# A change to a kernel

A Trainium2 kernel in Tile for eight cores. Each change is traced through the code before it is run; then its result is given, and at the end why.

## The inputs

From the reference program:

~~~python
D_MODEL = 1024
BATCH = 1
SEQ = 512
DEPTH = 2
N_A_LAYERS = DEPTH // 2
N_B_LAYERS = DEPTH - N_A_LAYERS
GDN_HEADS = 8
GDN_DK = 128
GDN_DV = 128
GDN_QK_WIDTH = GDN_HEADS * GDN_DK
GDN_V_WIDTH = GDN_HEADS * GDN_DV
GDN_CONV = 4
GDN_CHUNK = 64
GDN_IN_WIDTH = 2 * GDN_QK_WIDTH + 2 * GDN_V_WIDTH + 2 * GDN_HEADS
FOX_HEADS = 16
FOX_HD = 64
FOX_WIDTH = FOX_HEADS * FOX_HD
FOX_QBLOCK = 128
KV_WIDTH = 2 * FOX_WIDTH + FOX_HEADS
D_FF = int(math.ceil(8 * D_MODEL / 3 / 256) * 256)
RMS_EPS = 1e-6
kernel_name = "yoco_gdn_fox_hybrid"
_drawn_inputs = setup_float32
def setup_float32(seed: int = 0) -> dict:
    key = jax.random.key(0)
    ks = jax.random.split(key, 20)
    f32 = jnp.float32
    def w(k, shape, fan_in):
        return jax.random.normal(k, shape, f32) * (fan_in ** -0.5)
    def gain(k, shape):
        return 1.0 + 0.1 * jax.random.normal(k, shape, f32)
    x = jax.random.normal(ks[0], (BATCH, SEQ, D_MODEL), f32)
    a_init = jax.random.uniform(ks[9], (N_A_LAYERS, GDN_HEADS), f32, 1.0, 16.0)
    dt = jnp.exp(jax.random.uniform(ks[10], (N_A_LAYERS, GDN_HEADS), f32, math.log(1e-3), math.log(0.1)))
    return {
        "x": x,
        "pre_mix_norm": gain(ks[1], (DEPTH, D_MODEL)),
        "post_mix_norm": gain(ks[2], (DEPTH, D_MODEL)),
        "pre_ffn_norm": gain(ks[3], (DEPTH, D_MODEL)),
        "post_ffn_norm": gain(ks[4], (DEPTH, D_MODEL)),
        "w_ffn_in": w(ks[5], (DEPTH, D_MODEL, 2 * D_FF), D_MODEL),
        "w_ffn_out": w(ks[6], (DEPTH, D_FF, D_MODEL), D_FF),
        "gdn_w_in": w(ks[7], (N_A_LAYERS, D_MODEL, GDN_IN_WIDTH), D_MODEL),
        "gdn_conv": w(ks[8], (N_A_LAYERS, GDN_CONV, 2 * GDN_QK_WIDTH + GDN_V_WIDTH), GDN_CONV),
        "gdn_a_log": jnp.log(a_init),
        "gdn_dt_bias": dt + jnp.log(-jnp.expm1(-dt)),
        "gdn_out_norm": gain(ks[11], (N_A_LAYERS, GDN_DV)),
        "gdn_w_out": w(ks[12], (N_A_LAYERS, GDN_V_WIDTH, D_MODEL), GDN_V_WIDTH),
        "kv_norm": gain(ks[13], (D_MODEL,)),
        "w_kv": w(ks[14], (D_MODEL, KV_WIDTH), D_MODEL),
        "b_forget": 2.0 + 0.5 * jax.random.normal(ks[15], (FOX_HEADS,), f32),
        "fox_w_q": w(ks[16], (N_B_LAYERS, D_MODEL, FOX_WIDTH), D_MODEL),
        "fox_w_o": w(ks[17], (N_B_LAYERS, FOX_WIDTH, D_MODEL), FOX_WIDTH),
    }
def setup_float32(seed=0):
    import zlib
    import numpy as np
    out = dict(_drawn_inputs(seed))
    spreads = {}
    factors = {}
    for name, (base, spread) in spreads.items():
        noise = np.random.default_rng([zlib.crc32(name.encode()), seed]).standard_normal(out[name].shape)
        drawn = base * np.exp(spread * noise) if base else spread * noise
        out[name] = __import__('jax').numpy.asarray(drawn.astype(out[name].dtype))
    for name, factor in factors.items():
        out[name] = (out[name] * factor).astype(out[name].dtype)
    return out
def setup_inputs():
    return {k: jnp.asarray(v).astype(jnp.bfloat16) for k, v in setup_float32(0).items()}
~~~

## The kernel

This version passes the check below. Parts that the changes do not touch are left out, as marked.

~~~python
import math
import ml_dtypes
import numpy as np
import concourse.bass as bass
from concourse import mybir
CORES = [list(range(8))]
ALU = mybir.AluOpType
DepClass = mybir.DependencyClass
ACTF = mybir.ActivationFunctionType
AX = mybir.AxisListType.X
BF = mybir.dt.bfloat16
F32 = mybir.dt.float32
EPS = 1e-6
NEG = -1e30
LEVELS = [1, 2, 4, 8, 16, 32, 64]
FT = [(0, 128), (128, 128), (256, 96)]
def input_shard_spec():
    eight = ("core_a", "core_b", "hbm")
    return {
        "w_ffn_out": (None, eight, None),
        "gdn_a_log": (None, eight),
        "gdn_dt_bias": (None, eight),
        "b_forget": (eight,),
    }
def _constants():
    a = np.arange(128)[:, None]
    b = np.arange(128)[None, :]
    cols = [np.where(b > a, -NEG, 0.0), np.where(a > b, NEG, 0.0)]
    for s in LEVELS:
        n = np.arange(64)[None, :] // s
        cols.append(np.where((a // (2 * s) == n) & ((a // s) % 2 == 1), -1.0, 0.0))
    cols.append(np.where(a == 2 * np.arange(64)[None, :], -1.0, 0.0))
    cols.append((a <= b) * 1.0)
    return np.eye(128).astype(ml_dtypes.bfloat16), np.concatenate(cols, axis=1).astype(ml_dtypes.bfloat16)
def kernel(tc, ins, outs):
    nc = tc.nc
    out = outs[0]
    PE, V, S, G, Q = nc.tensor, nc.vector, nc.scalar, nc.gpsimd, nc.sync
# ... lines 39 to 41 left out
    NB = cb_np.shape[1]
    with tc.sbuf_pool(name="sb", bufs=1) as pool, tc.sbuf_pool(name="wk", bufs=2) as work, tc.sbuf_pool(name="one", bufs=1) as one, tc.psum_pool(name="pa", bufs=4) as pa, tc.psum_pool(name="pb", bufs=4) as pb:
        def sb(name, shape, dt=BF):
            return pool.tile(shape, dt, name=name)
        def wk(tag, shape, dt=BF):
            return work.tile(shape, dt, name=tag, tag=tag)
        turn = [0]
        def bank(which=None, bf=False):
            if which is None:
                which = turn[0]
                turn[0] ^= 1
            shape, dt = ([128, 1024], BF) if bf else ([128, 512], F32)
            return (pb.tile(shape, dt, name="psb", tag="psb") if which else pa.tile(shape, dt, name="psa", tag="psa"))
        def bankb(which=None):
            return bank(which, True)
        xs = wk("hg", [128, 4, 1024])
# ... lines 58 to 61 left out
        ident = identt[:]
# ... lines 63 to 67 left out
        def load_w(j):
            Q.dma_start(out=wqkvz[:, :, j * 128:(j + 1) * 128], in_=win[:, :, bass.ds(pid * 128 + j * 1024, 128)])
# ... lines 70 to 83 left out
        maskB = cb[:, 128:256]
# ... lines 85 to 97 left out
        wout = one.tile([128, 8, 1024], BF, name="wout", tag="wo")
# ... lines 99 to 120 left out
        def order(after, before, cls=DepClass.NoSync):
            tc.add_manual_dep(after.ins, before.ins.name, mybir.DependencyInfo(cls, mybir.DependencyReason.DATA), reason="order")
        acts, tables = [], []
        def act(*a, **kw):
            i = S.activation(*a, **kw)
            if tables:
                order(i, tables[-1])
            acts.append(i)
            return i
        def table(name):
            t = S.preload_act_table_set(name)
            for i in acts:
                order(t, i)
            if tables:
                order(t, tables[-1])
            acts.clear()
            tables.append(t)
        LNEXP, SILU = "natural_log_exp_and_others", "silu_and_others"
# ... lines 139 to 142 left out
        eps = epst[:, 0:1]
        onesb_t = sb("onesb", [128, 128])
        V.memset(onesb_t[:], 1.0)
        onesb = onesb_t[:]
# ... lines 147 to 152 left out
        def nbc(i):
            return normf[:, i * 8:i * 8 + 8].unsqueeze(2).to_broadcast([128, 8, 64])
        PRE_MIX, POST_MIX, PRE_FFN, POST_FFN, KVN = 0, 2, 4, 6, 8
        def v3(t):
            return t[:].rearrange("p (k t) -> p k t", k=8)
        def ch(i):
            return slice(i * 128, (i + 1) * 128)
        def all_gather(dst, src, pattern="R p k t -> S p k (R t)"):
            with tc.collective(replica_groups=CORES, shared_outs=[dst], sems=1) as cc:
                (s,) = cc.sems
                inc = cc.remote_dma_broadcast_einops(dst, src, remote_sem=s, repeat=pattern)
                cc.wait_inc(s, inc, acquire=[dst])
        def all_to_all(dst, src):
            with tc.collective(replica_groups=CORES, shared_outs=[dst], sems=1) as cc:
                (s,) = cc.sems
                inc = cc.remote_dma_broadcast_einops(dst, src, remote_sem=s, rearrange="R p S f -> S p R f")
                cc.wait_inc(s, inc, acquire=[dst])
        def tok3(ap):
            return ap.rearrange("p (r t) -> p r t", r=8)
        def half(t, s, which):
            return t.rearrange("p (n two s) -> p n two s", two=2, s=s)[:, :, which, :]
        def ns(ap, s):
            return ap.rearrange("p (n s) -> p n s", s=s)
        def bc128(c):
            return c.to_broadcast([128, 128])
        def colb(c):
            return c.unsqueeze(2).to_broadcast([128, 4, 128])
        zz = sb("zz", [128, 512])
# ... lines 181 to 185 left out
        def warm(n):
            for _ in range(n):
                w_ = bank(1)
                PE.matmul(w_[:], zz[:, 0:128], zz[:], start=True, stop=True)
        manual = tc.manual_schedule(engines={mybir.EngineType.PE, mybir.EngineType.Activation, mybir.EngineType.DVE})
        manual.__enter__()
        junk = [one.tile([128, 512], BF, name="junk%d" % i, tag="fs%d" % (3 + i)) for i in range(2)]
        hA = wk("hg", [128, 8, 512])
        ssx = sb("ssx", [128, 4, 4], F32)
        identft = sb("identf", [128, 128], F32)
        identf = identft[:]
        V.tensor_copy(identf, ident)
        T = [sb("T%d" % i, [128, 256]) for i in range(2)]
        X = [sb("X%d" % i, [128, 256]) for i in range(2)]
        for i in range(2):
            for t in (T, X):
                G.tensor_copy(t[i][:].rearrange("p (i c) -> p i c", i=2), ident.unsqueeze(1).to_broadcast([128, 2, 128]))
        def stats_a(b):
            act(junk[0][:], xs[:, b, 0:512], ACTF.Square, accum_out=ssx[:, 0, b:b + 1])
        def stats_v(b, i=1):
            c_ = slice(512 * i, 512 * i + 512)
            V.tensor_tensor_reduce(junk[1][:], xs[:, b, c_], xs[:, b, c_], 1.0, 0.0, ALU.mult, ALU.add, ssx[:, i, b:b + 1])
        def stats(b):
            stats_a(b)
            stats_v(b)
        def evac_v(hf, tps):
            for k in range(4):
                V.tensor_scalar(hA[:, k, hf * 256:hf * 256 + 256], tps[0][:, k * 256:k * 256 + 256], normf[:, k:k + 1], None, ALU.mult)
        def evac_a(hf, tps):
            for k in range(4, 8):
                act(hA[:, k, hf * 256:hf * 256 + 256], tps[1][:, (k - 4) * 256:(k - 3) * 256], ACTF.Copy, scale=normf[:, k:k + 1])
        warm(5)
        tps0 = [bankb(0) for _ in range(2)]
        tps1 = [bankb(0) for _ in range(2)]
        def xpose_b(b, tps):
            for k in range(8):
                c0 = (k % 4) * 256 + (b % 2) * 128
                PE.transpose(tps[k // 4][:, c0:c0 + 128], xs[:, b, ch(k)], ident)
        rr = ssx[:, 2, :]
        def rscale(hf):
            h_ = slice(2 * hf, 2 * hf + 2)
            V.tensor_tensor(rr[:, h_], ssx[:, 0, h_], ssx[:, 1, h_], ALU.add)
        def rexp(hf):
            h_ = slice(2 * hf, 2 * hf + 2)
            act(rr[:, h_], rr[:, h_], ACTF.Ln, bias=eps, scale=1.0 / 1024)
            act(rr[:, h_], rr[:, h_], ACTF.Exp, scale=-0.5)
        def rrow(hf):
            p_ = bank(1)
            for i in range(2):
                PE.matmul(p_[:, ch(i)], bc128(rr[:, 2 * hf + i:2 * hf + i + 1]), identf, start=True, stop=True)
            return p_
        rsb = sb("rsb", [128, 512], F32)
        hs = [slice(0, 256), slice(256, 512)]
        xpose_b(0, tps0)
        stats(0)
        nps = bankb(1)
        PE.transpose(nps[:, 0:16], rows[0:16, :], ident[0:16, 0:16])
        V.tensor_copy(normf[:, 0:16], nps[:, 0:16])
        xpose_b(1, tps0)
# ... lines 245 to 253 left out
        stats_v(2, 0)
        act(rsb[:, hs[0]], rs0[:, 0:256], ACTF.Copy)
        cps_ = bankb(1)
        PE.transpose(cps_[:, 0:13], rowc[0:13, :], ident[0:13, 0:13])
        ctf = sb("ctf", [128, 13], F32)
        act(ctf[:], cps_[:, 0:13], ACTF.Copy)
        evac_a(1, tps1)
        kps = [bank(0), bank(0)]
        def kproj(hf):
            for k in range(8):
                PE.matmul(kps[hf][:, 0:256], wqkvz[:, k, ch(1)], hA[:, k, hs[hf]], start=(k == 0), stop=(k == 7))
        ba = bank(1)
        def bamm(js):
            for j in js:
                for k in range(8):
                    PE.matmul(ba[:, 2 * j:2 * j + 2], hA[:, k, ch(j)], wba[:, k, :], start=(k == 0), stop=(k == 7))
        kproj(0)
        bamm((0, 1))
        onf = ctf[:, 12:13]
        cdiag = sb("cdiag", [128, 12, 128])
        for j in (4, 5, 6, 7, 8, 9, 10, 11):
            G.tensor_scalar(cdiag[:, j, :], ident, ctf[:, j:j + 1], None, ALU.mult)
        trif = sb("trif", [128, 128], F32)
        G.tensor_copy(trif[:], trib)
        tri = trif[:]
        for j in (0, 1, 2, 3):
            G.tensor_scalar(cdiag[:, j, :], ident, ctf[:, j:j + 1], None, ALU.mult)
        V.tensor_tensor(cpad[:, 1, 3:259], kps[0][:, 0:256], rsb[:, hs[0]], ALU.mult)
        stats_v(2, 1)
        stats(3)
# ... lines 284 to 288 left out
        V.tensor_copy(gsf[:, 0:2], gsc[:])
        act(gsf[:, 2:3], gsf[:, 0:1], ACTF.Exp)
        nega, dtb = gsf[:, 2:3], gsf[:, 1:2]
        bav = ba[:, 0:8].rearrange("p (j c) -> p c j", c=2)
# ... lines 293 to 295 left out
        spb, spa = sm[:, 2, :], sm[:, 3, :]
        g, lnb, beta, nG, eG, ekd, egl, be, Gc, Gb = [sm[:, i, :] for i in range(6, 16)]
        sg_ = {}
        def conv(j, which):
            p_ = bank(which)
            for i in range(4):
                PE.matmul(p_[:], cdiag[:, 4 * j + i, :], cpad[:, j, i:i + 512], start=(i == 0), stop=(i == 3))
            return p_
        def convh(hf):
            p_ = bank(0)
            for i in range(4):
                PE.matmul(p_[:, 0:256], cdiag[:, 4 + i, :], cpad[:, 1, i + 256 * hf:i + 256 * hf + 256], start=(i == 0), stop=(i == 3))
            return p_
        def sig1(src, n, w=512):
            sg_[n] = (wk("sg_e", [128, 512], F32)[:, 0:w], wk("sg_s", [128, 512])[:, 0:w])
            act(sg_[n][0], src, ACTF.Exp, scale=-1.0)
        def sig2(n):
            act(sg_[n][0], sg_[n][0], ACTF.Ln, bias=1.0)
        def sig3(n):
            act(sg_[n][1], sg_[n][0], ACTF.Exp, scale=-1.0)
            return sg_[n][1]
        ck = sb("cv1", [128, 512])
        kT = sb("kT", [128, 512])
        sqk = wk("sq", [128, 512])
        rnk = wk("rn", [128, 512])
        lnr = wk("lnr", [128, 512], F32)
        U = sb("U", [128, 512])
        decTb = sb("decTb", [128, 512])
        def kmul(hf, cv):
            V.tensor_tensor(ck[:, hs[hf]], cv[:, 0:256], sg_["k%d" % hf][1], ALU.mult)
            V.tensor_tensor(sqk[:, hs[hf]], ck[:, hs[hf]], ck[:, hs[hf]], ALU.mult)
        def knorm_pe(hf):
            p_ = bank(0)
            PE.matmul(p_[:, 0:256], onesb, sqk[:, hs[hf]], start=True, stop=True)
            return p_
        def knorm(hf, p_):
            act(lnr[:, hs[hf]], p_[:, 0:256], ACTF.Ln, bias=eps)
            act(rnk[:, hs[hf]], lnr[:, hs[hf]], ACTF.Exp, scale=-0.5)
        def kfin(hf):
            V.tensor_tensor(kT[:, hs[hf]], ck[:, hs[hf]], rnk[:, hs[hf]], ALU.mult)
        def kk_pe(hf):
            p_ = bank(0)
            for i in range(2):
                c_ = ch(2 * hf + i)
                PE.matmul(p_[:, ch(i)], kT[:, c_], kT[:, c_], start=True, stop=True)
            return p_
        def u_of(hf, p_):
            V.tensor_tensor(U[:, hs[hf]], p_[:, 0:256], decTb[:, hs[hf]], ALU.mult)
        def grow_pe(src, hf, which):
            p_ = bank(which)
            for i in range(2):
                PE.matmul(p_[:, ch(i)], bc128(src[:, 2 * hf + i:2 * hf + i + 1]), identf, start=True, stop=False)
                PE.matmul(p_[:, ch(i)], ident, maskB, start=False, stop=True)
            return p_
        def dec_of(dst, p_, hf):
            for i in range(2):
                act(dst[:, ch(2 * hf + i)], p_[:, ch(i)], ACTF.Exp, bias=nG[:, 2 * hf + i:2 * hf + i + 1])
        def proj(j, which):
            p_ = bank(which)
            def mms(ks):
                for k in ks:
                    PE.matmul(p_[:], wqkvz[:, k, ch(j)], hA[:, k, :], start=(k == 0), stop=(k == 7))
            return p_, mms
# ... lines 359 to 362 left out
        sig1(cv0[:, 0:256], "k0", 256)
        V.tensor_tensor(vv, bav, rr.unsqueeze(1).to_broadcast([128, 2, 4]), ALU.mult)
        V.tensor_scalar(vv[:, 0, :], vv[:, 0, :], -1.0, None, ALU.mult)
        V.tensor_scalar(vv[:, 1, :], vv[:, 1, :], dtb, None, ALU.add)
        act(sp2, vv, ACTF.Abs)
        act(rsb[:, hs[1]], rs1[:, 0:256], ACTF.Copy)
        act(sp2, sp2, ACTF.Exp, scale=-1.0)
        V.tensor_tensor(cpad[:, 1, 259:515], kps[1][:, 0:256], rsb[:, hs[1]], ALU.mult)
        sig2("k0")
        act(sp2, sp2, ACTF.Ln, bias=1.0)
        sig3("k0")
        V.scalar_tensor_tensor(sp2, vv, 0.0, sp2, ALU.max, ALU.add)
# ... lines 375 to 387 left out
        V.tensor_scalar(nG, gps[:, 0:4], -1.0, None, ALU.mult)
        V.tensor_copy(Gc, gps[:, 0:4])
        gb0 = grow_pe(Gb, 0, 1)
        knorm(0, kn0)
# ... lines 392 to 394 left out
        kmul(1, cv1)
        dec_of(decTb, gb0, 0)
        h = {}
        h["qp"] = proj(0, 1)
# ... lines 399 to 402 left out
        u_of(0, kk0)
        dec_of(decTb, gb1, 1)
        knorm(1, kn1)
        wps = {}
        def stepA_pe(li, j):
            s = LEVELS[li]
            wp = wps[j] = bank(0)
            for i in range(2):
                r_ = half(ident if s == 1 else T[j][:, ch(i)], s, 0)
                PE.matmul(ns(wp[:, i * 64:(i + 1) * 64], s), U[:, ch(2 * j + i)], r_, start=True, stop=True)
        def stepA_dve(li, j):
            s = LEVELS[li]
            wp = wps[j]
            if s == 1:
                w1 = w1s[j] = wk("w1", [128, 128])
                V.tensor_tensor(w1[:].rearrange("p (i c) -> p i c", i=2), wp[:, 0:128].rearrange("p (i c) -> p i c", i=2),
                                lmask[0].unsqueeze(1).to_broadcast([128, 2, 64]), ALU.mult)
                return
            V.tensor_tensor(half(Ws[j][li - 1][:], s, 0).rearrange("p (i n) s -> p i n s", i=2), wp[:, 0:128].rearrange("p (i n s) -> p i n s", i=2, s=s),
                            ns(lmask[li], s).unsqueeze(1).to_broadcast([128, 2, 64 // s, s]), ALU.mult)
        def stepX1(j):
            x1 = wk("x1", [128, 128])
            G.tensor_tensor(x1[:].rearrange("p (i c) -> p i c", i=2), half(U[:, 256 * j:256 * j + 256], 1, 1).rearrange("p (i n) o -> p i (n o)", i=2),
                            m1t.unsqueeze(1).to_broadcast([128, 2, 64]), ALU.mult)
            G.tensor_tensor(half(X[j][:], 1, 1), half(X[j][:], 1, 1), x1[:].unsqueeze(2), ALU.add)
        uts = {}
        def stepB(li, j):
            s = LEVELS[li]
            W, Xj = Ws[j][li - 1], X[j]
            if s != 64:
                uts[j] = bank(0)
                for i in range(2):
                    PE.matmul(ns(uts[j][:, i * 64:(i + 1) * 64], s), Xj[:, ch(i)], half(W[:, ch(i)], s, 0), start=True, stop=True)
            ux = bank(0)
            for i in range(2):
                PE.matmul(ns(ux[:, i * 64:(i + 1) * 64], s), W[:, ch(i)], half(Xj[:, ch(i)], s, 1), start=True, stop=False)
                PE.matmul(ns(ux[:, i * 64:(i + 1) * 64], s), ident, half(Xj[:, ch(i)], s, 1), start=False, stop=True)
            act(half(Xj[:], s, 1), ns(ux[:, 0:128], s), ACTF.Copy)
        def stepT(li, j):
            s = LEVELS[li]
            if s == 1:
                V.tensor_tensor(half(T[j][:], 1, 0), half(T[j][:], 1, 0), w1s[j][:].unsqueeze(2), ALU.add)
            elif s != 64:
                V.tensor_tensor(half(T[j][:], s, 0), half(T[j][:], s, 0), ns(uts[j][:, 0:128], s), ALU.add)
        w1s = {}
        rhs = sb("rhs", [128, 4, 256])
        kd = sb("kd", [128, 4, 128])
        decT = sb("decT", [128, 512])
        eGr = sb("eGr", [128, 512])
        zs = sb("zs", [128, 512])
        gz = sb("gz", [128, 512])
        cq = sb("cv0", [128, 512])
        vT = sb("cv2", [128, 512])
        qT = sb("qT", [128, 512])
        qd = sb("qd", [128, 512])
        aqk = sb("aqk", [128, 512])
        def f_smalls():
            act(eG, gps[:, 0:4], ACTF.Exp)
            act(egl, gps[:, 4:8], ACTF.Exp)
            act(beta, lnb, ACTF.Exp)
            act(ekd, ekd, ACTF.Exp)
            act(be, Gb, ACTF.Exp)
        def f_g3(i):
            def f():
                if i == 0:
                    h["g3"] = bank(1)
                PE.matmul(h["g3"][:, ch(i)], bc128(Gc[:, i:i + 1]), identf, start=True, stop=False)
                PE.matmul(h["g3"][:, ch(i)], ident, maskB, start=False, stop=True)
            return f
        def f_cq(a, b):
            def f():
                if a == 0:
                    h["cq"] = bank(1)
                for i in range(a, b):
                    PE.matmul(h["cq"][:], cdiag[:, i, :], cpad[:, 0, i:i + 512], start=(i == 0), stop=(i == 3))
            return f
        def f_cpv():
            V.tensor_tensor(cpad[:, 2, 3:515], vproj[:], rsb[:], ALU.mult)
        def part(fn, i):
            return lambda: fn(ch(i))
        def f_g2alloc():
            h["g2"] = bank(1)
        def f_grow2(a, b):
            def f():
                for i in range(a, b):
                    PE.matmul(h["g2"][:, ch(i)], bc128(Gc[:, i:i + 1]), identf, start=True, stop=True)
            return f
        def f_eGr():
            act(eGr[:], h["g2"][:], ACTF.Exp)
        def f_dec(hf):
            return lambda: dec_of(decT, h["g3"][:, hs[hf]], hf)
        def f_qmul(s_):
            V.tensor_tensor(cq[:, s_], h["cq"][:, s_], sg_["q"][1][:, s_], ALU.mult)
        def f_sqq():
            h["sqq"] = wk("sq", [128, 512])
            V.tensor_tensor(h["sqq"][:], cq[:], cq[:], ALU.mult)
        def f_qn():
            h["qn"] = bank(1)
            PE.matmul(h["qn"][:], onesb, h["sqq"][:], start=True, stop=True)
        def f_qln():
            h["lnq"] = wk("lnr", [128, 512], F32)
            act(h["lnq"][:], h["qn"][:], ACTF.Ln, bias=eps)
        def f_qex():
            h["rnq"] = wk("rn", [128, 512])
            act(h["rnq"][:], h["lnq"][:], ACTF.Exp, scale=-0.5, bias=epst[:, 1:2])
        def f_qT():
            V.tensor_tensor(qT[:], cq[:], h["rnq"][:], ALU.mult)
            G.tensor_tensor(qd[:], qT[:], eGr[:], ALU.mult)
        def f_qk():
            h["qk"] = bank(1)
            for i in range(4):
                PE.matmul(h["qk"][:, ch(i)], kT[:, ch(i)], qT[:, ch(i)], start=True, stop=True)
        def f_aqk():
            V.tensor_tensor(aqk[:], h["qk"][:], decT[:], ALU.mult)
        def f_ktp():
            h["ktp"] = bankb(1)
            for i in range(4):
                PE.transpose(h["ktp"][:, ch(i)], kT[:, ch(i)], ident)
        def k3():
            return h["ktp"][:, 0:512].rearrange("p (i d) -> p i d", i=4)
        k3t = sb("k3t", [128, 512])
        def f_k3():
            act(k3t[:], h["ktp"][:, 0:512], ACTF.Copy)
            kv = k3t[:].rearrange("p (i d) -> p i d", i=4)
            G.tensor_tensor(kd[:], kv, colb(ekd), ALU.mult)
            G.tensor_tensor(rhs[:, :, 0:128], kv, colb(be), ALU.mult)
        def f_cv(a, b):
            def f():
                if a == 0:
                    h["cv"] = bank(1)
                for i in range(a, b):
                    PE.matmul(h["cv"][:], cdiag[:, 8 + i, :], cpad[:, 2, i:i + 512], start=(i == 0), stop=(i == 3))
            return f
        def f_vmul(s_):
            V.tensor_tensor(vT[:, s_], h["cv"][:, s_], sg_["v"][1][:, s_], ALU.mult)
        def f_vtp():
            h["vtp"] = bankb(1)
            for i in range(4):
                PE.transpose(h["vtp"][:, ch(i)], vT[:, ch(i)], ident)
        def f_rhsv(a, b):
            def f():
                for i in range(a, b):
                    act(rhs[:, i, 128:256], h["vtp"][:, ch(i)], ACTF.Copy, scale=beta[:, i:i + 1])
            return f
        def f_z(a, b):
            def f():
                if a == 0:
                    h["z"] = proj(3, 1)
                h["z"][1](range(a, b))
            return f
        def f_zs():
            V.tensor_tensor(zs[:], h["z"][0][:], rsb[:], ALU.mult)
        def f_gz():
            G.tensor_tensor(gz[:], zs[:], sg_["z"][1], ALU.mult)
        def f_q(a, b):
            def f():
                h["qp"][1](range(a, b))
            return f
        def f_cpq(s_):
            V.tensor_tensor(cpad[:, 0, 3 + s_.start:3 + s_.stop], h["qp"][0][:, s_], rsb[:, s_], ALU.mult)
        dve_at = {
            (1, 2): [part(f_cpq, 0)],
            (1, 3): [part(f_cpq, 1)],
            (2, 0): [part(f_cpq, 2)],
            (2, 1): [part(f_cpq, 3)],
            (3, 2): [part(f_vmul, 0)],
            (3, 3): [part(f_vmul, 1)],
            (4, 0): [part(f_vmul, 2)],
            (4, 1): [part(f_vmul, 3)],
            (4, 3): [part(f_qmul, 0)],
            (5, 0): [part(f_qmul, 1)],
            (5, 1): [part(f_qmul, 2)],
            (5, 2): [part(f_qmul, 3)],
            (5, 3): [f_sqq],
            (6, 3): [f_zs, f_qT],
        }
        pe_at = {
            (1, 0): [f_q(6, 7)],
            (1, 1): [f_q(7, 8)],
            (1, 2): [f_cv(0, 1)],
            (1, 3): [f_cv(1, 2)],
            (2, 0): [f_cv(2, 3)],
            (2, 1): [f_cv(3, 4), f_g2alloc],
            (2, 2): [f_cq(0, 1)],
            (2, 3): [f_cq(1, 2)],
            (3, 0): [f_cq(2, 3)],
            (3, 1): [f_cq(3, 4)],
            (3, 2): [f_grow2(0, 2)],
            (3, 3): [f_grow2(2, 4)],
            (4, 0): [f_g3(0), f_g3(1)],
            (4, 1): [f_g3(2)],
            (4, 2): [f_vtp],
            (4, 3): [f_g3(3)],
            (5, 0): [f_z(0, 1)],
            (5, 1): [f_z(1, 2)],
            (5, 2): [f_z(2, 3)],
            (5, 3): [f_z(3, 4)],
            (6, 0): [f_qn, f_z(4, 5)],
            (6, 1): [f_z(5, 6)],
            (6, 2): [f_z(6, 8)],
        }
        act_at = {
            (1, 0): [f_k3],
            (2, 2): [lambda: sig1(h["cv"][:], "v")],
            (2, 3): [lambda: sig2("v")],
            (3, 0): [lambda: sig3("v")],
            (3, 2): [lambda: sig1(h["cq"][:], "q")],
            (3, 3): [lambda: sig2("q")],
            (4, 0): [lambda: sig3("q")],
            (4, 2): [f_eGr],
            (4, 3): [f_rhsv(0, 2)],
            (5, 0): [f_rhsv(2, 4)],
            (5, 1): [f_dec(0)],
            (5, 2): [f_dec(1)],
            (6, 1): [f_qln],
            (6, 2): [f_qex],
        }
        def run(tab, key):
            for f in tab.get(key, []):
                f()
        stepA_pe(0, 0)
        vmm(range(6, 8))
        f_smalls()
        stepA_dve(0, 0)
        stepT(0, 0)
        stepX1(0)
        kfin(1)
        f_q(0, 2)()
        kk1 = kk_pe(1)
        f_q(2, 3)()
        f_cpv()
        u_of(1, kk1)
        stepA_pe(1, 0)
        f_q(3, 4)()
        stepA_pe(0, 1)
        f_q(4, 6)()
        stepA_dve(0, 1)
        stepX1(1)
        f_ktp()
        for li in range(1, 7):
            run(act_at, (li, 0))
            stepA_dve(li, 0)
            stepB(li, 0)
            run(dve_at, (li, 0))
            run(pe_at, (li, 0))
            run(act_at, (li, 1))
            stepT(li - 1, 1)
            stepA_pe(li, 1)
            run(dve_at, (li, 1))
            run(pe_at, (li, 1))
            run(act_at, (li, 2))
            stepT(li, 0)
            if li < 6:
                stepA_pe(li + 1, 0)
            run(dve_at, (li, 2))
            run(pe_at, (li, 2))
            run(act_at, (li, 3))
            stepA_dve(li, 1)
            stepB(li, 1)
            run(dve_at, (li, 3))
            run(pe_at, (li, 3))
        wu = sb("wu", [128, 4, 256])
        MT = sb("MT", [128, 2, 128])
        qe = sb("qe", [128, 512])
        og = sb("og", [128, 512])
        St = [None] * 3
        def wu_of(j):
            for i in range(2):
                p_ = bank(0)
                PE.matmul(p_[:, 0:256], X[j][:, ch(i)], rhs[:, 2 * j + i, :], start=True, stop=True)
                if i == 0:
                    V.tensor_copy(wu[:, 2 * j + i, :], p_[:, 0:256])
                else:
                    act(wu[:, 2 * j + i, :], p_[:, 0:256], ACTF.Copy)
        def state(i):
            sp = bank(1)
            PE.matmul(sp[:, 0:128], kd[:, i, :], wu[:, i, 128:256], start=True, stop=(i == 0))
            if i > 0:
                PE.matmul(sp[:, 0:128], MT[:, i - 1, :], St[i - 1][:], start=False, stop=True)
            s_ = sb("St%d" % i, [128, 128])
            V.tensor_copy(s_[:], sp[:, 0:128])
            St[i] = s_
        def mt(j):
            c = 1 + j
            mp = bank(0)
            PE.matmul(mp[:, 0:128], wu[:, c, 0:128], kd[:, c, :], start=True, stop=True)
            V.scalar_tensor_tensor(MT[:, j, :], ident, egl[:, c:c + 1], mp[:, 0:128], ALU.mult, ALU.subtract)
        def qeff(lo, hi):
            qp = bank(0)
            for i in range(lo, hi):
                PE.matmul(qp[:, ch(i)], wu[:, i, 0:128], aqk[:, ch(i)], start=True, stop=True)
            V.tensor_tensor(qe[:, 128 * lo:128 * hi], qd[:, 128 * lo:128 * hi], qp[:, 128 * lo:128 * hi], ALU.subtract)
        def outs_a(j):
            op = bank(1)
            for i in range(2 * j, 2 * j + 2):
                o_ = slice((i - 2 * j) * 128, (i - 2 * j) * 128 + 128)
                PE.matmul(op[:, o_], wu[:, i, 128:256], aqk[:, ch(i)], start=True, stop=(i == 0))
                if i > 0:
                    PE.matmul(op[:, o_], St[i - 1][:], qe[:, ch(i)], start=False, stop=True)
            sqo = wk("sqo", [128, 256])
            act(sqo[:], op[:, 0:256], ACTF.Square)
            return op, sqo
        def outs_b(j, op, sqo):
            gs = slice(256 * j, 256 * j + 256)
            ssp = bank(1)
            PE.matmul(ssp[:, 0:256], onesb, sqo[:], start=True, stop=True)
            om = wk("om", [128, 256])
            V.scalar_tensor_tensor(om[:], op[:, 0:256], onf, gz[:, gs], ALU.mult, ALU.mult)
            lno = wk("lno", [128, 256], F32)
            act(lno[:], ssp[:, 0:256], ACTF.Ln, bias=eps, scale=1.0 / 128)
            act(lno[:], lno[:], ACTF.Exp, scale=-0.5)
            V.tensor_tensor(og[:, gs], om[:], lno[:], ALU.mult)
        wu_of(0)
        f_qk()
        wu_of(1)
        sig1(zs[:], "z")
        sig2("z")
        f_aqk()
        sig3("z")
        f_gz()
        state(0)
        mt(0)
        mt(1)
        state(1)
        qeff(1, 2)
        qeff(2, 4)
        state(2)
        oa = outs_a(0)
        ob = outs_a(1)
        outs_b(0, *oa)
        outs_b(1, *ob)
        warm(3)
        nps2 = bankb(1)
        PE.transpose(nps2[:, 0:72], rows[0:72, :], ident[0:72, 0:72])
        V.tensor_copy(normf[:, 16:72], nps2[:, 16:72])
        bff = sb("bff", [128, 2], F32)
        V.tensor_copy(bff[:], bfg[:])
        xtp = bankb(1)
        for k in range(8):
            PE.transpose(xtp[:, k * 64:(k + 1) * 64], xq[:, ch(k)], ident[0:64, 0:64])
        x0 = sb("x0", [128, 512], F32)
        V.tensor_copy(x0[:], xtp[:, 0:512])
        manual.__exit__(None, None, None)
        def warm_on(src, n):
            for _ in range(n):
                w_ = bank()
                PE.matmul(w_[:], zz[:, 0:128], src, start=True, stop=True)
        SEGS = [(0, 6), (6, 2)]
        def out_proj(o_, w_, name):
            oall = sb(name, [128, 8, 64])
            all_to_all(oall[:], v3(o_))
            warm_on(o_[:], 5)
            segs = []
            for c0, n in SEGS:
                p_ = bank()
                for c in range(c0, c0 + n):
                    for h in range(8):
                        PE.matmul(p_[:, (c - c0) * 64:(c - c0 + 1) * 64], w_[:, h, c * 128:(c + 1) * 128], oall[:, h, :], start=(h == 0), stop=(h == 7))
                segs.append((p_, c0, n))
            return segs
        def sumsq(segs, extra=None):
            ss = bank()
            for t, c0, n in segs:
                sq = wk("sq", [128, 512])
                act(sq[:, 0:n * 64], t[:, 0:n * 64], ACTF.Square)
                if extra:
                    extra(t, c0, n)
                for k in range(n):
                    PE.matmul(ss[:, 0:64], onesb, sq[:, k * 64:(k + 1) * 64], start=(c0 + k == 0), stop=(c0 + k == 7))
            return ss
        def scaled(dst, segs, w):
            for t, c0, n in segs:
                V.tensor_tensor(dst[:, c0 * 64:(c0 + n) * 64].rearrange("p (k t) -> p k t", k=n), t[:, 0:n * 64].rearrange("p (k t) -> p k t", k=n),
                                w[:, c0:c0 + n].unsqueeze(2).to_broadcast([128, n, 64]), ALU.mult)
        def rs_of(ss, out_, dt):
            ln = wk("ln64", [128, 65], F32)[:, 0:64]
            act(ln[:], ss[:, 0:64], ACTF.Ln, bias=eps, scale=1.0 / 1024)
            act(out_, ln[:], ACTF.Exp, scale=-0.5)
        def b64(t, n=8):
            return t.unsqueeze(1).to_broadcast([128, n, 64])
        def wbc(t):
            return t.unsqueeze(2).to_broadcast([128, 8, 64])
        def nw(i):
            return normf[:, i * 8:i * 8 + 8]
        class Next:
            pass
        def chain(xin, xw0, segs, wpost, wboth, name, early=False):
            n = Next()
            fw = wk("fwb", [128, 512])
            ss = sumsq(segs, lambda t, c0, m: scaled(fw, [(t, c0, m)], wboth))
            warm_on(zz[:], 6 if early else 4)
            rsbf = wk("rsbf", [128, 64])
            ln = wk("ln64", [128, 65], F32)[:, 0:64]
            act(ln[:], ss[:, 0:64], ACTF.Ln, bias=eps, scale=1.0 / 1024)
            act(rsbf[:], ln[:], ACTF.Exp, scale=-0.5)
            rs = wk("rs", [128, 64], F32)
            act(rs[:], ln[:], ACTF.Exp, scale=-0.5)
            n.hT = wk("hg", [128, 8, 512])
            R = 65 if early else 64
            rgt = one.tile([128, 520], F32, name="rg", tag="rg")
            n.rg = rgt[:, 0:8 * R].rearrange("p (r t) -> p r t", r=8)
            xw = wk("xwb", [128, 512])
            n.x = sb(name, [128, 512], F32)
            parts = [(0, 2), (2, 4), (4, 8)] if early else [(0, 2), (2, 8)]
            ctx = tc.collective(replica_groups=CORES, shared_outs=[n.hT[:, a:b, :] for a, b in parts] + [n.rg], sems=len(parts) + 1)
            cc = ctx.__enter__()
            incs = []
            for hf, (k0, k1) in enumerate(parts):
# ... lines 811 to 813 left out
                V.tensor_tensor(xw[:, c_], fw[:, c_], xw0[:, c_], ALU.add)
                incs.append(cc.remote_dma_broadcast_einops(n.hT[:, k0:k1, :], xw[:, c_].rearrange("p (k t) -> p k t", t=64), remote_sem=cc.sems[hf], repeat="R p k t -> S p k (R t)"))
            def send_r(r_):
                incs.append(cc.remote_dma_broadcast_einops(n.rg, r_, remote_sem=cc.sems[len(parts)], repeat="R p t -> S p R t"))
            if early:
                ss2 = bank()
                sq2 = wk("sq", [128, 512])
                for k0, k1 in parts:
                    c_ = slice(k0 * 64, k1 * 64)
                    act(sq2[:, c_], xw[:, c_], ACTF.Square)
                    for k in range(k0, k1):
                        PE.matmul(ss2[:, 0:64], onesb, sq2[:, k * 64:(k + 1) * 64], start=(k == 0), stop=(k == 7))
                for k in range(8):
                    for d in range(2):
                        PE.matmul(ss2[64 * d:64 * d + 64, 64:65], sq2[:, k * 64:(k + 1) * 64], onesb[:, 0:1], start=(k == 0), stop=(k == 7))
                r_ = wk("rown", [128, 65], F32)
                ln2 = wk("ln64", [128, 65], F32)
                act(ln2[:], ss2[:, 0:65], ACTF.Ln, bias=eps, scale=1.0 / 1024)
                act(r_[:], ln2[:], ACTF.Exp, scale=-0.5)
                send_r(r_[:])
            warm_on(xw[:], 5 if early else 4)
            for hf, (k0, k1) in enumerate(parts):
                cc.wait_inc(cc.sems[hf], incs[hf], acquire=[n.hT[:, k0:k1, :]])
            fwp = one.tile([128, 512], F32, name="fw", tag="fw")
# ... lines 838 to 840 left out
            def finish():
                if not early:
                    ss2 = sumsq([(n.x, 0, 8)])
                    r_ = wk("rown", [128, 65], F32)[:, 0:64]
                    rs_of(ss2, r_, F32)
                    send_r(r_)
                cc.wait_inc(cc.sems[len(parts)], incs[len(parts)], acquire=[n.rg])
                ctx.__exit__(None, None, None)
            n.finish = finish
            if early:
                finish()
            n.rb = n.rg[:, :, 0:64] if early else n.rg.rearrange("p r t -> p (r t)")
            return n
        def ffn(l, nx, extra=None, gap=None):
            hT, rb = nx.hT, nx.rb
            ac = one.tile([128, 3, 512], BF, name="act", tag="act")
            ps = [[bank(0), bank(1)] for _ in FT]
            def mms(m, gu, ks):
                f0, fn = FT[m]
                off = 352 * gu
                for k in ks:
                    i = PE.matmul(ps[m][gu][0:fn, :], wgu[l][:, k, off + f0:off + f0 + fn], hT[:, k, :], start=(k == 0), stop=(k == 7))
                return i
# ... lines 864 to 872 left out
            def omm(c, ms):
                if c not in outs_:
                    outs_[c] = bank()
                for m in ms:
                    fn = FT[m][1]
                    PE.matmul(outs_[c][:], w2[l][0:fn, m, c * 128:(c + 1) * 128], ac[0:fn, m, :], start=(m == 0), stop=(m == 2))
            def tail(m):
                fn = FT[m][1]
                gs = wk("gs", [128, 512])
                V.tensor_tensor(gs[0:fn], ps[m][0][0:fn, :], rb[0:fn, :], ALU.mult)
                sg = wk("sg", [128, 512])
                act(sg[0:fn], gs[0:fn], ACTF.Silu)
                su = wk("su", [128, 512])
                V.tensor_tensor(su[0:fn], ps[m][1][0:fn, :], rb[0:fn, :], ALU.mult)
                V.tensor_tensor(ac[0:fn, m, :], sg[0:fn], su[0:fn], ALU.mult)
            for m in range(3):
                first = mms(m, 0, range(2, 8)) if m == 0 else mms(m, 0, range(2, 8)) and first
                mms(m, 1, range(2, 8))
                tail(m)
# ... lines 892 to 896 left out
            PIECES = [(0, 2), (2, 2), (4, 2), (6, 1), (7, 1)]
            fs = [one.tile([128, 8, 64 * n], BF, name="fs%d" % pc, tag="fs%d" % pc) for pc, (_, n) in enumerate(PIECES)]
            fr = [one.tile([128, 8, 64 * n], BF, name="fr%d" % pc, tag="fr%d" % pc) for pc, (_, n) in enumerate(PIECES)]
            with tc.collective(replica_groups=CORES, shared_outs=[t[:] for t in fr], sems=5) as cc:
                incs = []
                for pc, (c0, n) in enumerate(PIECES):
                    for c in range(c0, c0 + n):
# ... lines 904 to 906 left out
                        if c % 2 == 0:
                            V.tensor_copy(dst, tok3(outs_[c][:]))
                        else:
                            act(dst, tok3(outs_[c][:]), ACTF.Copy)
                    incs.append(cc.remote_dma_broadcast_einops(fr[pc][:], fs[pc][:], remote_sem=cc.sems[pc], rearrange="R p S f -> S p R f"))
                segs = [(bank(), c0, n) for c0, n in SEGS]
                for pc, (c0, n) in enumerate(PIECES):
# ... lines 914 to 916 left out
                    elif pc == 2:
                        warm_on(fs[1][:, 0:4, :].rearrange("p a b -> p (a b)"), 1)
                    t, s0, _ = segs[0 if c0 < 6 else 1]
                    for r in range(8):
                        PE.matmul(t[:, (c0 - s0) * 64:(c0 - s0 + n) * 64], ident, fr[pc][:, r, :], start=(r == 0), stop=(r == 7))
            return segs, first
        manual = tc.manual_schedule(engines={mybir.EngineType.PE, mybir.EngineType.Activation, mybir.EngineType.DVE})
# ... lines 924 to 928 left out
        V.tensor_tensor(v3(xw0), v3(x0), wbc(nw(PRE_FFN)), ALU.mult)
        mixA = out_proj(og, wout, "oallA")
        n1 = chain(x0, xw0, mixA, nw(POST_MIX), wpn[:, 0, :], "x1")
        xw1 = wk("xw0", [128, 512])
        def fox_weights():
            V.tensor_copy(xw1[:], n1.x[:])
            for k in range(8):
                V.tensor_scalar(wk_[:, k, :], wk_[:, k, :], normf[:, 64 + k:65 + k], None, ALU.mult)
                V.tensor_scalar(wv_[:, k, :], wv_[:, k, :], normf[:, 64 + k:65 + k], None, ALU.mult)
                V.tensor_scalar(wf_[:, k, :], wf_[:, k, :], normf[:, 64 + k:65 + k], None, ALU.mult)
                V.tensor_scalar(wq_[:, k, :], wq_[:, k, :], normf[:, 8 + k:9 + k], None, ALU.mult)
        fA, first = ffn(0, n1, fox_weights)
        wo = one.tile([128, 8, 1024], BF, name="wo", tag="wo")
# ... lines 942 to 950 left out
        def kq(p_, w_, ks):
            for k in ks:
                PE.matmul(p_[:], w_[:, k, :], hB[:, k, :], start=(k == 0), stop=(k == 7))
# ... lines 954 to 966 left out
        for h in range(2):
            V.tensor_copy(rc[hs0[h], :], n2.rg.rearrange("p (j two) t -> p j two t", two=2)[hs0[h], :, h, 64])
        V.tensor_tensor(fv, fps[:, 0:8].rearrange("p (j h) -> p j h", h=2), rc[:].unsqueeze(2).to_broadcast([128, 4, 2]), ALU.mult)
        V.tensor_tensor(fv, fv, bff[:].unsqueeze(1).to_broadcast([128, 4, 2]), ALU.add)
        act(fl[:, 1, :], fl[:, 0, :], ACTF.Abs)
        act(fl[:, 1, :], fl[:, 1, :], ACTF.Exp, scale=-1.0)
        act(fl[:, 1, :], fl[:, 1, :], ACTF.Ln, bias=1.0)
        V.scalar_tensor_tensor(fl[:, 2, :], fl[:, 0, :], 0.0, fl[:, 1, :], ALU.min, ALU.subtract)
        kq(qp2, wq_, (4, 5))
# ... lines 976 to 980 left out
        cps = bank(0)
        PE.matmul(cps[:, 0:8], tri, fl[:, 2, :], start=True, stop=False)
        PE.matmul(cps[:, 2:8], onesf, pre[:, 2:8], start=False, stop=True)
        kq(qp2, wq_, (6, 7))
        vps = [bank(1), bank(0)]
        def vmm_(js):
            for j in js:
                for k in range(8):
                    PE.matmul(vps[j // 2][:, ch(j % 2)], hB[:, k, ch(j)], wv_[:, k, :], start=(k == 0), stop=(k == 7))
# ... lines 990 to 998 left out
        for h in range(2):
            a0 = 64 - 64 * h
            for j in range(4):
                PE.matmul(augp[h][a0:a0 + 3, ch(j)], spl[:, 2 * j + h, :], ident, start=True, stop=True)
        V.tensor_tensor(tok3(ka[1][hs0[1], :]), tok3(kp[hs0[1], :]), rB[hs0[1]], ALU.mult)
        for h in range(2):
# ... lines 1005 to 1015 left out
        def at_scores(u):
            h, i = seq[u]
            n = 128 * (i + 1)
            sp = sps[u] = bank(0)
            PE.matmul(sp[:, 0:n], qa[h][:, ch(i)], ka[h][:, 0:n], start=True, stop=False)
            PE.matmul(sp[:, ch(i)], ident, maskA, start=False, stop=True)
        def at_max(u):
            n = 128 * (seq[u][1] + 1)
            V.tensor_reduce(mx[:, u:u + 1], sps[u][:, 0:n], AX, ALU.min)
        def at_exp(u):
            n = 128 * (seq[u][1] + 1)
            pn = wk("pn", [128, 512])
            act(pn[:, 0:n], sps[u][:, 0:n], ACTF.Exp, scale=-1.0, bias=mx[:, u:u + 1])
            pts[u] = pn
        def at_tp(u):
            i = seq[u][1]
            tps[u] = bankb(1)
            for j in range(i + 1):
                PE.transpose(tps[u][:, ch(j)], pts[u][:, ch(j)], ident)
        def at_copy(u):
            n = 128 * (seq[u][1] + 1)
            pt = wk("pt", [128, 512])
            if u % 2 == 0:
                V.tensor_copy(pt[:, 0:n], tps[u][:, 0:n])
            else:
                act(pt[:, 0:n], tps[u][:, 0:n], ACTF.Copy)
            pts[u] = pt
        def at_pv(u):
            h, i = seq[u]
            if h == 0:
                pvs[i] = bank(1)[:, 0:130].rearrange("p (h c) -> p h c", h=2)
            for j in range(i + 1):
                PE.matmul(pvs[i][:, h, :], pts[u][:, ch(j)], va[:, j, h, :], start=(j == 0), stop=(j == i))
        def at_norm(i):
            ons[i] = wk("on", [128, 128])
            rec = sums[:, 2 * i:2 * i + 2]
            V.reciprocal(rec, pvs[i][:, :, 64])
            V.tensor_tensor(ons[i][:].rearrange("p (h c) -> p h c", h=2), pvs[i][:, :, 0:64], rec.unsqueeze(2).to_broadcast([128, 2, 64]), ALU.mult)
        def at_back(i):
            otps[i] = bankb(1)
            PE.transpose(otps[i][:, 0:128], ons[i][:], ident)
        def at_of(i):
            act(of[:, ch(i)], otps[i][:, 0:128], ACTF.Copy)
        def va_(js):
            for j in js:
                act(va[:, j, :, 0:64], vps[j // 2][:, ch(j % 2)].rearrange("p (h c) -> p h c", h=2), ACTF.Copy, scale=rc[:, j:j + 1])
# ... lines 1062 to 1096 left out
        def backT(dst, src, ks):
            for k in ks:
                a, kk = k // 4, k % 4
                PE.transpose(dst[64 * a:64 * a + 64, ch(kk)], src[:, k * 64:(k + 1) * 64], ident)
        def keep_x3():
            xb = wk("fwb", [128, 512])
            V.tensor_copy(xb[:], n3.x[:])
            xt = bankb(1)
            backT(xt, xb, range(8))
            act(x3T[:], xt[:, 0:512], ACTF.Copy)
# ... lines 1107 to 1137 left out
~~~

## The check

Each version is built for the chip and then run in the instruction-level simulator with its race detector on. The run must end, and the outputs must be finite and agree with the reference within bounds. A version can fail by a data race, a semaphore race, a deadlock, NaN or inf, wrong values, a read of memory that it has not written, or a refusal by the build. The simulator fills memory that was never written with NaN and refuses most reads of bytes that still belong to an earlier tile. Tile gives a tile its slot at its first write; tiles of one tag take their slots in the order in which the code first writes them, while other ready work may be reordered; a deadlock over slots is found when the kernel is built. The race detector takes semaphore waits and drains, with what follows from them, as order. Queue order serves between TensorE's matmuls and transposes, except in the row-tile case below; on another engine it does not order a compute instruction's write after an earlier compute instruction's read, whatever the distance. It also counts as data races, when nothing orders them, two engines on one PSUM bank and 32-partition quadrant, reads included; two matmuls from different row tiles of one tiling mode into one bank and quadrant; and two Pool instructions in which different Q7 cores both read or both write the same 16 partitions, the cores being counted from each operand's start partition. A wait on an engine's compute instruction covers its earlier compute instructions. Most reads of SBUF or PSUM bytes last written under another tensor's name are refused, padding included.

## Change 1, to the kernel above

~~~diff
--- before.py
+++ after.py
@@ -462,13 +462,8 @@
             act(beta, lnb, ACTF.Exp)
             act(ekd, ekd, ACTF.Exp)
             act(be, Gb, ACTF.Exp)
-        def f_g3(i):
-            def f():
-                if i == 0:
-                    h["g3"] = bank(1)
-                PE.matmul(h["g3"][:, ch(i)], bc128(Gc[:, i:i + 1]), identf, start=True, stop=False)
-                PE.matmul(h["g3"][:, ch(i)], ident, maskB, start=False, stop=True)
-            return f
+        def f_mask():
+            PE.matmul(h["g2"][:].rearrange("p (i c) -> p i c", i=4), ident, maskB.unsqueeze(1).to_broadcast([128, 4, 128]), start=False, stop=True, skip_group_check=True)
         def f_cq(a, b):
             def f():
                 if a == 0:
@@ -490,7 +485,7 @@
         def f_eGr():
             act(eGr[:], h["g2"][:], ACTF.Exp)
         def f_dec(hf):
-            return lambda: dec_of(decT, h["g3"][:, hs[hf]], hf)
+            return lambda: dec_of(decT, h["g2"][:, hs[hf]], hf)
         def f_qmul(s_):
             V.tensor_tensor(cq[:, s_], h["cq"][:, s_], sg_["q"][1][:, s_], ALU.mult)
         def f_sqq():
@@ -536,7 +531,6 @@
         def f_vmul(s_):
             V.tensor_tensor(vT[:, s_], h["cv"][:, s_], sg_["v"][1][:, s_], ALU.mult)
         def f_vtp():
-            h["vtp"] = bankb(1)
             for i in range(4):
                 PE.transpose(h["vtp"][:, ch(i)], vT[:, ch(i)], ident)
         def f_rhsv(a, b):
@@ -547,6 +541,7 @@
         def f_z(a, b):
             def f():
                 if a == 0:
+                    h["vtp"] = bankb(1)
                     h["z"] = proj(3, 1)
                 h["z"][1](range(a, b))
             return f
@@ -565,16 +560,15 @@
             (1, 3): [part(f_cpq, 1)],
             (2, 0): [part(f_cpq, 2)],
             (2, 1): [part(f_cpq, 3)],
-            (3, 2): [part(f_vmul, 0)],
-            (3, 3): [part(f_vmul, 1)],
-            (4, 0): [part(f_vmul, 2)],
-            (4, 1): [part(f_vmul, 3)],
+            (3, 3): [part(f_vmul, 0)],
+            (4, 0): [part(f_vmul, 1)],
+            (4, 1): [part(f_vmul, 2)],
+            (4, 2): [part(f_vmul, 3)],
             (4, 3): [part(f_qmul, 0)],
             (5, 0): [part(f_qmul, 1)],
             (5, 1): [part(f_qmul, 2)],
             (5, 2): [part(f_qmul, 3)],
             (5, 3): [f_sqq],
-            (6, 3): [f_zs, f_qT],
         }
         pe_at = {
             (1, 0): [f_q(6, 7)],
@@ -587,19 +581,17 @@
             (2, 3): [f_cq(1, 2)],
             (3, 0): [f_cq(2, 3)],
             (3, 1): [f_cq(3, 4)],
-            (3, 2): [f_grow2(0, 2)],
-            (3, 3): [f_grow2(2, 4)],
-            (4, 0): [f_g3(0), f_g3(1)],
-            (4, 1): [f_g3(2)],
-            (4, 2): [f_vtp],
-            (4, 3): [f_g3(3)],
-            (5, 0): [f_z(0, 1)],
-            (5, 1): [f_z(1, 2)],
-            (5, 2): [f_z(2, 3)],
-            (5, 3): [f_z(3, 4)],
-            (6, 0): [f_qn, f_z(4, 5)],
-            (6, 1): [f_z(5, 6)],
-            (6, 2): [f_z(6, 8)],
+            (3, 2): [f_grow2(0, 1)],
+            (3, 3): [f_grow2(1, 2)],
+            (4, 0): [f_grow2(2, 3)],
+            (4, 1): [f_grow2(3, 4)],
+            (4, 3): [f_z(0, 1), f_vtp],
+            (5, 0): [f_mask, f_z(1, 2)],
+            (5, 1): [f_z(2, 3)],
+            (5, 2): [f_z(3, 4)],
+            (5, 3): [f_z(4, 5)],
+            (6, 0): [f_z(5, 6), f_qn],
+            (6, 1): [f_z(6, 8)],
         }
         act_at = {
             (1, 0): [f_k3],
@@ -610,10 +602,10 @@
             (3, 3): [lambda: sig2("q")],
             (4, 0): [lambda: sig3("q")],
             (4, 2): [f_eGr],
-            (4, 3): [f_rhsv(0, 2)],
-            (5, 0): [f_rhsv(2, 4)],
+            (5, 0): [f_rhsv(0, 2)],
             (5, 1): [f_dec(0)],
             (5, 2): [f_dec(1)],
+            (5, 3): [f_rhsv(2, 4)],
             (6, 1): [f_qln],
             (6, 2): [f_qex],
         }
@@ -658,7 +650,8 @@
             run(pe_at, (li, 2))
             run(act_at, (li, 3))
             stepA_dve(li, 1)
-            stepB(li, 1)
+            if li < 6:
+                stepB(li, 1)
             run(dve_at, (li, 3))
             run(pe_at, (li, 3))
         wu = sb("wu", [128, 4, 256])
@@ -699,38 +692,49 @@
                 PE.matmul(op[:, o_], wu[:, i, 128:256], aqk[:, ch(i)], start=True, stop=(i == 0))
                 if i > 0:
                     PE.matmul(op[:, o_], St[i - 1][:], qe[:, ch(i)], start=False, stop=True)
-            sqo = wk("sqo", [128, 256])
-            act(sqo[:], op[:, 0:256], ACTF.Square)
-            return op, sqo
-        def outs_b(j, op, sqo):
+            act(sqo[:, 256 * j:256 * j + 256], op[:, 0:256], ACTF.Square)
+            PE.matmul(ssp[:, 256 * j:256 * j + 256], onesb, sqo[:, 256 * j:256 * j + 256], start=True, stop=True)
+            return op
+        def outs_m(j, op):
             gs = slice(256 * j, 256 * j + 256)
-            ssp = bank(1)
-            PE.matmul(ssp[:, 0:256], onesb, sqo[:], start=True, stop=True)
-            om = wk("om", [128, 256])
-            V.scalar_tensor_tensor(om[:], op[:, 0:256], onf, gz[:, gs], ALU.mult, ALU.mult)
-            lno = wk("lno", [128, 256], F32)
-            act(lno[:], ssp[:, 0:256], ACTF.Ln, bias=eps, scale=1.0 / 128)
-            act(lno[:], lno[:], ACTF.Exp, scale=-0.5)
-            V.tensor_tensor(og[:, gs], om[:], lno[:], ALU.mult)
+            V.scalar_tensor_tensor(om[:, gs], op[:, 0:256], onf, gz[:, gs], ALU.mult, ALU.mult)
+        wb = []
+        def warmz():
+            if len(wb) % 3 == 0:
+                wb.append(bank(0))
+            else:
+                wb.append(wb[-1])
+            PE.matmul(wb[-1][:], zz[:, 0:128], zz[:], start=True, stop=True)
         wu_of(0)
+        stepB(6, 1)
+        state(0)
+        mt(0)
+        f_zs()
+        f_qT()
+        wu_of(1)
         f_qk()
-        wu_of(1)
+        state(1)
+        mt(1)
+        f_aqk()
         sig1(zs[:], "z")
+        qeff(1, 2)
+        state(2)
+        qeff(2, 4)
         sig2("z")
-        f_aqk()
         sig3("z")
         f_gz()
-        state(0)
-        mt(0)
-        mt(1)
-        state(1)
-        qeff(1, 2)
-        qeff(2, 4)
-        state(2)
+        sqo = wk("sq", [128, 512])
+        om = wk("rn", [128, 512])
+        lno = wk("lnr", [128, 512], F32)
+        rno = wk("rn", [128, 512])
+        ssp = bank(0)
         oa = outs_a(0)
         ob = outs_a(1)
-        outs_b(0, *oa)
-        outs_b(1, *ob)
+        outs_m(0, oa)
+        outs_m(1, ob)
+        act(lno[:], ssp[:], ACTF.Ln, bias=eps, scale=1.0 / 128)
+        act(rno[:], lno[:], ACTF.Exp, scale=-0.5)
+        V.tensor_tensor(og[:], om[:], rno[:], ALU.mult)
         warm(3)
         nps2 = bankb(1)
         PE.transpose(nps2[:, 0:72], rows[0:72, :], ident[0:72, 0:72])
~~~

### Trace

1. Hunks in order.
- `f_g3` (own `bank(1)`, row matmul and mask matmul per chunk) becomes `f_mask`: one 512-column matmul into `h["g2"]`, `start=False`.
- `f_dec` reads `h["g2"]`.
- `f_vtp` loses its allocation; `f_z` with `a == 0` makes `h["vtp"]`.
- `dve_at`: vmul one place later; `f_zs`, `f_qT` leave.
- `pe_at`: grow2 one chunk per place, then z, vtp, mask, qn.
- `act_at`: rhsv moved.
- The last `stepB(6, 1)` goes behind `wu_of(0)`.
- `outs_a`/`outs_b` become `outs_a`/`outs_m`, sharing `ssp`, `sqo`, `om`, `lno`, `rno` (tags sq, rn, lnr); `warmz` is defined.
- The tail is reordered.

2. psb slots: can a first write wait on a later reader? First writes run: cv at (1,2), cq at (2,2), g2 at (3,2), z and then vtp at (4,3), qn at (6,0). At (4,3) cv has had its last reader, `f_vmul` of part 3 at (4,2). Live are cq, g2, z, vtp: four of four. qn at (6,0) needs one: cq's last reader is `f_qmul` at (5,2) and g2's is `f_dec(1)` at act (5,2), both earlier in the code. qp ended at (2,1). The `f_g2alloc` call at (2,1) takes no slot, since the first write decides. No cycle shows.

3. Does z get all eight k? (4,3): 0; (5,0): 1; (5,1): 2; (5,2): 3; (5,3): 4; (6,0): 5; (6,1): 6 and 7. `start` falls on k=0 and `stop` on k=7, and the bank holds nothing else. `f_vtp` at (4,3) follows `f_z(0, 1)`, which makes the tile, and follows all four vmul parts. `f_rhsv(0, 2)` at act (5,0) and `f_rhsv(2, 4)` at act (5,3) read it afterwards. That order holds.

4. Is the operand of `f_mask` legal? `maskB` is `cb[:, 128:256]`, bf16, broadcast to [128, 4, 128]: 512 moving columns, the limit, with a bf16 stationary `ident`. The output is 512 fp32, one bank. It fits.

5. Does `f_mask` add onto the four rows? The row writer is
`PE.matmul(h["g2"][:, ch(i)], bc128(Gc[:, i:i + 1]), identf, start=True, stop=True)`.
The Trainium skill's PSUM page states that a `first_mm` matmul clears the written bits, not the data, over the whole 2 KiB bank in the quadrants it writes, and then sets its own columns. All 128 partitions are written, so all four quadrants are affected. By hand:
- (3,2), i=0: bank cleared, bits set on columns 0 to 127.
- (3,3), i=1: bank cleared again, bits only on 128 to 255; the data of 0 to 127 stays.
- (4,0), i=2: bits only on 256 to 383.
- (4,1), i=3: bits only on 384 to 511.
`f_eGr` at act (4,2) reads data, which is right in all 512 columns; an ACT read changes no bits. The z and vtp matmuls go to other banks.

6. At (5,0) `f_mask` runs with `start=False`. Columns 384 to 511 have the bit set: the mask is added. Columns 0 to 383 have it clear: the mask replaces the row. So `h["g2"]` holds bare `maskB` for chunks 0, 1 and 2. The removed `f_g3` put each mask matmul directly after the `start=True` of its own columns, so its bits were still set. `skip_group_check=True` changes no flag that the chip executes. This fault is certain on every schedule, since TensorE matmuls complete in program order.

7. What does decT become? `dec_of` computes `Exp` of the bank with `bias=nG[:, 2 * hf + i]`. For key j and query t it should be exp(G_t − G_j), at most 1 where j ≤ t. For chunks 0 to 2 it is now exp(0 − G_j) where j ≤ t, and 0 elsewhere. `nG` is `gps` times −1, with `gps` the in-chunk running sum of a negative log decay, so the exponent is positive and grows with j.

8. How large? Per token the decay is A times softplus(a + dt_bias), with A uniform in 1 to 16 and softplus(dt_bias) equal to dt, log-uniform in 0.001 to 0.1. The projected a has spread near 1, so the mean is about 1.65·A·dt and 128 tokens give about 211·A·dt. exp leaves fp32 and bf16 range above about 88, that is for A·dt above about 0.42. For one head that has a chance near one in seven; over eight heads some head probably reaches it. The seed is fixed but its draw cannot be evaluated by hand.

9. If it is reached, the `Exp` in `dec_of` itself gives inf; carried on, `f_aqk` would multiply `qk` by it, and `PE.matmul(op[:, o_], wu[:, i, 128:256], aqk[:, ch(i)], ...)` would mix infs of both signs, giving inf or NaN in `op`. Below it, `act(sqo[...], op[...], ACTF.Square)` already overflows once |op| passes about 1.8e19, an exponent near 46, which is likelier still over eight heads. If the drawn decays are mild, the values are finite and far off.

10. The remaining places. `stepB(6, 1)` runs before `wu_of(1)`, the only reader of `X[1]` afterwards. `state(0)` needs wu[0]; `mt(0)` wu[1]; `state(1)` MT[0]; `mt(1)` and `state(2)` wu[2], all after `wu_of(1)`. `f_zs` precedes `sig1(zs[:], "z")`; `f_qT` precedes `f_qk`. These are in order.

11. Tags: sq gives sqk, sqq, sqo, and the slot of sqk is long free. rn gives rnk, rnq, om, rno: rno takes the slot of rnq, last read in `f_qT`, while om keeps the other. lno is third in its tag, after `lnq` was read. `ssp` is written in two halves with `start=True`; the second clears bits only, the first half's data stays, and nothing accumulates there later. `warmz` is never called.

12. Weighing. Slots, ordering and operands close on printed lines. The certain fault is the whole-bank clear by each `f_grow2` start, so `f_mask` overwrites three of four chunks. The build has no printed reason to refuse it. The result is exp of an unbalanced positive sum: overflow is the likelier first sign, with finite wrong values as the alternative if the drawn decays are mild. The forecast is inf or NaN, with wrong values second.

Verdict before the run: it produces NaN or inf (chance of passing: 6 in 100).

### Result

The version produced NaN or inf.

~~~text
concourse.bass_interp.WorkerFailure: Worker process crashed during simulation: 3 (exit code 1), 5 (exit code 1), 6 (exit code 1)
Worker 3 raised bass_rust.NonfiniteError: dt.float32@psb_818_set:[[512, 128], [1, 256]]_acted has 1454 nonfinite elements, 4.437255859375%
(The other workers' errors are in this exception's `raised`, and on stderr.)
~~~

## Trying a fix

Steps 5, 6 and 9. Worker 3's 1454 nonfinite elements, 4.437 % of 128 by 256, fit the 256-column Square of `op` in `outs_a`, a psb bank. The repair must keep all four rows' written bits until `f_mask`, so only the row of chunk 0 may start.

~~~diff
--- before.py
+++ after.py
@@ -481,5 +481,5 @@
             def f():
                 for i in range(a, b):
-                    PE.matmul(h["g2"][:, ch(i)], bc128(Gc[:, i:i + 1]), identf, start=True, stop=True)
+                    PE.matmul(h["g2"][:, ch(i)], bc128(Gc[:, i:i + 1]), identf, start=(i == 0), stop=True, skip_group_check=(i > 0))
             return f
         def f_eGr():
~~~

Chunk 0 clears the whole bank. Chunks 1 to 3 find clear bits, overwrite and set them, so `f_eGr` still reads bare rows and `f_mask` then adds in all 512 columns. The one new risk is the group bookkeeping for a non-starting write to fresh columns; the same argument that `f_mask` carries declares it, and the written bits remain followed. A fault in the reordered tail could still have been hidden, but its slots and readers recount cleanly. Chance of passing: 88 in 100.

The patched version passed the check.

The pass confirms steps 5 and 6 as the cause: the patch alters this one matmul's flags alone. It cures the fault, adds no order and keeps the single `f_mask`; it gives up no overlap. What it gives up is the group check on the rows of chunks 1 to 3, judging by the argument's name. The patched version was not run on a chip.

## Why change 1 failed

The rule comes from the Trainium skill's PSUM page: a matmul with `first_mm` clears the written bits of the whole 2 KiB bank in the quadrants it writes, and a later one without it adds only where the bit is set. Before the change each mask matmul directly followed the starting matmul of its own columns, so no other start came between them. By that page's trn2 measurements a chip would lose the rows too, so it is harmed (not run).

The trace in hindsight. Steps 5 and 6 decided it, and the patched version's pass bears them out. The failing run settles whether the drawn decays are strong enough for an overflow at all: worker 3 met nonfinite values; workers 5 and 6 crashed too, but their errors are not printed.

Step 9 named two routes. An inf in `aqk` would fill whole columns of `op` and cannot alone explain a count of 1454, which is 11 columns of 128 and 46 more; the Square route can. No step claimed a second fault, and the pass shows none.

To carry over. When several start matmuls in one PSUM bank are followed by one accumulating matmul over all their columns, list which columns still have their written bit on trn2: each start clears the whole bank in its quadrants, so of those that share a quadrant only the first may carry it.
